# A change to a kernel

A Trainium2 kernel in raw Bass. Each change is traced through the code before it is run; then its result is given, and at the end why.

## The inputs

From the reference program:

~~~python
D_MODEL = 1024
BATCH = 1
SEQ = 256
DEPTH = 1
CHUNK = 64
PLE_DIM = 256
EPS = 1e-6
D_SGU = 1024
SGU_BLOCK = 128
SGU_HEADS = 8
SGU_HEAD_DIM = D_SGU // SGU_HEADS
D_CONV = 1024
CONV_WIDTH = 31
D_POOL = 1024
POOL_WINDOWS = (2, 4, 8, 16)
POOL_GROUPS = len(POOL_WINDOWS)
POOL_GROUP_DIM = D_POOL // POOL_GROUPS
N_BRANCH = 3
D_IN = 2 * D_SGU + 2 * D_CONV + D_POOL + N_BRANCH * D_MODEL
SPLITS = (2 * D_SGU, 2 * D_SGU + 2 * D_CONV, 2 * D_SGU + 2 * D_CONV + D_POOL)
D_FF = -(-8 * D_MODEL // (3 * 256)) * 256
DEPTH_2 = 2
N_MIXERS = 2
N_RET_LAYERS = (DEPTH_2 + 1) // 2
N_MLA_LAYERS = DEPTH_2 // 2
DN_ALPHA = (2.0 * DEPTH_2) ** 0.25
DN_BETA = (8.0 * DEPTH_2) ** -0.25
LN_EPS = 1e-5
ROPE_BASE = 10000.0
RET_HEADS = 4
RET_DK = D_MODEL // RET_HEADS
RET_DV = 2 * RET_DK
RET_HK = RET_HEADS * RET_DK
RET_HV = RET_HEADS * RET_DV
RET_IN = 2 * RET_HK + 2 * RET_HV
RET_CHUNK = 128
MLA_HEADS = 8
MLA_NOPE = 128
MLA_ROPE = 64
MLA_VDIM = 128
MLA_Q_RANK = 384
def setup_inputs(seed=0):
    out = dict(first_inputs(seed))
    for name, value in second_inputs(seed + 1).items():
        if name != "x":
            out[name + "_2"] = value
    return out
def setup_inputs(seed=0):
    import zlib
    import numpy as np
    out = dict(_drawn_inputs(seed))
    spreads = {}
    factors = {'g_sgu_v': 3.093,
     'b_sgu_v': 7.964,
     'b_dw': 3.241,
     'b_conv_ln': 7.104,
     'ret_gn_g_2': 8.0,
     'ret_gn_b_2': 8.0,
     'mla_q_norm_2': 8.0,
     'mla_kv_norm_2': 8.0,
     'peer_u_2': 2.939}
    for name, (base, spread) in spreads.items():
        noise = np.random.default_rng([zlib.crc32(name.encode()), seed]).standard_normal(out[name].shape)
        drawn = base * np.exp(spread * noise) if base else spread * noise
        out[name] = __import__('jax').numpy.asarray(drawn.astype(out[name].dtype))
    for name, factor in factors.items():
        out[name] = (out[name] * factor).astype(out[name].dtype)
    return out
~~~

## The kernel

This version passes the check below. Parts that the changes do not touch are left out, as marked.

~~~python
import math
from contextlib import ExitStack, contextmanager
import concourse.bass as bass
from concourse import mybir
FP32 = mybir.dt.float32
I32 = mybir.dt.int32
U32 = mybir.dt.uint32
ALU = mybir.AluOpType
ACT = mybir.ActivationFunctionType
AX = mybir.AxisListType
P = 128
D = 1024
S = 256
KT = D // P
TT = S // P
# ... lines 16 to 27 left out
HEADS, TOPK, NKEYS = 8, 16, 128
EXPERTS = NKEYS * NKEYS
LOWEST = -3.0e38
RING = 8
AHEAD = 3
UNITS = TT * HEADS
# ... lines 34 to 39 stand in the diff
PI_B = 0.0019350051879882812
PI_C = TWO_PI - PI_A - PI_B
ROUND = 1.5 * 2.0 ** 23
TILES = 16
SLOTS = 4
# ... lines 45 to 75 left out
    def __init__(self, eng, sem, plain=None):
        self.eng, self.sem, self.n, self.i, self.per, self.plain = eng, sem, 0, None, 0, plain
# ... lines 78 to 96 left out
class Turns:
# ... lines 98 to 105 left out
    def wait(self, sem, count):
        if self.i is None:
            if count > 0:
                self.eng.wait_ge(sem, count)
        else:
            self.eng.wait_ge(sem, count + self.i)
# ... lines 112 to 130 left out
def repeat(eng, times, *counters):
    with eng.Fori(0, times) as i:
        for c, per in counters:
            c.enter(i, per)
        yield i
    for c, _ in counters:
        c.leave(times)
def build(nc, stream, first_heads, ret_out_held, keys, cols, rows, x_cm, p_cm, sgu_wt, rcnt_in, positions, decay, uv0, uv1, out):
    ctx = ExitStack()
    with ctx:
        def sb(name, shape, dt=FP32):
            return ctx.enter_context(nc.sbuf_tensor(name, shape, dt))
        def sem(name):
            return ctx.enter_context(nc.semaphore(name))
        WR = sb("w_ring", [P, SLOTS, TILES, P])
        CO = sb("channel_vectors", [P, NCOL])
        RO = sb("row_vectors", [P, 2, D])
        IDENT = sb("ident", [P, P])
        ALPHA_I = sb("alpha_ident", [P, P])
# ... lines 150 to 160 left out
        SPATIAL = AR[:, 0:D]
# ... lines 162 to 168 left out
        VT = region(55, TT, D)
# ... lines 170 to 210 left out
        VM = region(34, TT, D)
# ... lines 212 to 216 left out
        G = region(0, RING, 2 * D)
        SCO = region(64, 2 * HEADS * TT, NKEYS)
        QT = region(80, 16)
        HTM = region(101, TT, D)
        MIX1 = region(72, 2, D)
        DG = region(109, RING, P)
# ... lines 223 to 244 left out
        HD = sb("dots", [P, RING])
# ... lines 246 to 255 left out
        AUX = [psum(f"aux{i}") for i in range(4)]
        SEVEN = {1: ACC[0], 6: ACC[1], 2: ACC[2], 7: ACC[3], 5: AUX[0], 4: AUX[1], 3: AUX[2]}
        def seven_results(unit):
            at = 25 if unit < FFN_IN else 55
            return [AR[:, (at + 2 * j) * S:(at + 2 * j) * S + SEVEN_UNITS[unit][2]] for j in range(4)]
        def seven_sums(unit, j):
# ... lines 262 to 269 stand in the diff
            return CO[:, COL[name] + k:COL[name] + k + n]
        w_full = [sem(f"w_full{i}") for i in range(SLOTS)]
        w_free = [sem(f"w_free{i}") for i in range(SLOTS)]
        acc_full = [sem(f"acc_full{i}") for i in range(BANKS)]
        acc_free = [sem(f"acc_free{i}") for i in range(BANKS)]
# ... lines 275 to 299 left out
        projected = sem("projected")
# ... lines 301 to 311 left out
        freq_act, freq_dve = sem("freq_act"), sem("freq_dve")
        iota_ready = sem("iota_ready")
        scores_ready, probs_ready = sem("scores_ready"), sem("probs_ready")
        y_ready, yn_ready = sem("y_ready"), sem("yn_ready")
# ... lines 316 to 321 stand in the diff
        idx_ready = sem("idx_ready")
        top_ready = sem("top_ready")
        exp_ready = sem("exp_ready")
        gathered = [sem(f"gathered{i}") for i in range(RING)]
# ... lines 326 to 331 left out
        def _(sp):
            for j in (0, 2):
                sp.dma_start(X0[:, 2 * j:2 * j + 2, :], x_cm[:, 2 * j:2 * j + 2, :]).then_inc(x_loaded[j], 16)
            for s in range(SLOTS):
                sp.dma_start(WR[:, s, :, :], stream[s]).then_inc(w_full[s], 16)
            groups = BLOCKS // SLOTS
            def send(g, s):
                sp.wait_ge(w_free[s], g + 1 if s == SLOTS - 1 else g)
                sp.dma_start(WR[:, s, :, :], stream[bass.ds(SLOTS * g + s, 1)].rearrange("o p a b -> p (o a) b")
                             if not isinstance(g, int) else stream[SLOTS * g + s]).then_inc(w_full[s], 16)
            with sp.Fori(1, HELD // SLOTS) as g:
                for s in range(SLOTS):
                    send(g, s)
            for s in range(HELD % SLOTS):
                send(HELD // SLOTS, s)
            sp.wait_ge(dots_ready, PEER_SLOTS)
            for s in range(HELD % SLOTS, SLOTS):
                send(HELD // SLOTS, s)
            with sp.Fori(HELD // SLOTS + 1, groups) as g:
                for s in range(SLOTS):
                    send(g, s)
            for s in range(BLOCKS % SLOTS):
                send(groups, s)
            for tt in range(TT):
                for c in range(2):
                    sp.wait_ge(tokens_normed, 2 * TT + 2 * tt + c + 1)
                    sp.dma_start(out[0, tt * P:(tt + 1) * P, c * 512:(c + 1) * 512],
                                 HTM[:, tt, c * 512:(c + 1) * 512]).then_inc(stored, 16)
            sp.wait_ge(stored, 16 * 2 * TT)
        @block.tensor
        def _(pe):
# ... lines 363 to 365 left out
            def tile(i, width=1):
                b, at = divmod(t[0], TILES)
                first = at == 0
                if first:
                    if i is None:
                        pe.wait_ge(w_full[b % SLOTS], 16 * (b // SLOTS + 1))
                    else:
                        pe.wait_ge(w_full[b % SLOTS], 16 * (b // SLOTS + 1) + i * 16)
                t[0] += width
                w = WR[:, b % SLOTS, at:at + width, :]
                return w, ((b - 1) % SLOTS if first else None)
            def entered(ins, slot):
                if slot is not None:
                    ins.then_inc(w_free[slot], 1)
            def seven_step(unit, j, x, split, x_there=None, split_there=None, bank_there=None, aux_there=None):
                _, steps, w = SEVEN_UNITS[unit]
                step = SEVEN_STEP0[unit] + j
                b, slot = tile(None, w // 32)
# ... lines 384 to 395 left out
                for at, q in enumerate(order):
# ... lines 397 to 406 left out
                    elif unit and j == 0:
# ... lines 408 to 410 left out
                    if at == 0:
                        entered(last, slot)
                    elif at == 6:
                        last.then_inc(steps_done, 1)
                    elif j == steps - 1:
                        last.then_inc(product_ended, 1)
            def turn_f(unit, half):
# ... lines 418 to 420 left out
                for c in range(2):
                    for tt in range(TT):
                        at = (2 * half + c) * P
                        last = nc.tensor.transpose(AUX[3][:, c * S + tt * P:c * S + (tt + 1) * P],
                                                   FTM[:, tt, at:at + P], IDENT[:, :])
                last.then_inc(f_turned, 1)
            def token_sums():
                n["folded"] += 1
                pe.wait_ge(folded, n["folded"])
                for tt in range(TT):
                    last = nc.tensor.matmul(AUX[3][:, tt * P:(tt + 1) * P], SC[:, 0, tt * P:(tt + 1) * P], ONES[:, :],
                                            start=True, stop=True)
                last.then_inc(sums_ready, 1)
            def output_tile(x, kt, half, i=None, ready=None):
                for k in range(kt):
                    if ready:
                        ready(k)
                    w, slot = tile(i)
                    last = nc.tensor.matmul(ring.bank()[:, half * S:(half + 1) * S], w[:, 0, :], x[:, k, :],
                                            start=(k == 0), stop=(k == kt - 1))
                    entered(last, slot)
                return last
            def pairs(x, kt, tiles, halves_ready=None, i=None):
                for o in range(tiles):
                    if o % 2 == 0:
                        ring.wait_free()
                    last = output_tile(x, kt, o % 2, i, halves_ready if o == 0 else None)
                    if o % 2 or o == tiles - 1:
                        ring.filled(last)
            def token_major(x, kt, chunks, i=None):
                for _ in range(chunks):
# ... lines 452 to 457 left out
                    for k in range(kt):
                        w, slot = tile(i, 4)
                        w = w.rearrange("p a b -> p (a b)")
                        for tt, bank in enumerate((b0, b1)):
                            last = nc.tensor.matmul(bank[:, :], x[:, k, tt * P:(tt + 1) * P], w,
                                                    start=(k == 0), stop=(k == kt - 1))
                            if tt == 0:
                                entered(last, slot)
                                if k == kt - 1:
                                    ring.filled(last)
                    ring.filled(last)
            def loop(fn, times, *args):
                t0 = t[0]
                with repeat(pe, times, (ring, BANKS)) as i:
                    fn(*args, i=i)
                assert t[0] - t0 == SLOTS * TILES
                t[0] = t0 + SLOTS * TILES * times
# ... lines 475 to 532 left out
            def sums_from(base):
                return lambda j: pe.wait_ge(split_pool, base + j + 1)
# ... lines 535 to 598 left out
            def turn_back(s):
                for k in (2 * s, 2 * s + 1):
                    for tt in range(TT):
                        at = (k % 2) * S + tt * P
                        last = nc.tensor.matmul(AUX[s][:, at:at + P], FO[:, 2 * tt + k // 4, k % 4 * P:(k % 4 + 1) * P],
# ... lines 604 to 622 left out
            for e in range(RET_HEADS):
                if e:
                    pe.wait_ge(banks_read, 7 * (VALUES + 1) + 4 + e)
                for mt in range(TT):
                    for d in range(2):
                        last = nc.tensor.matmul(AUX[(e + 3) % 4][:, mt * S:(mt + 1) * S],
# ... lines 629 to 634 left out
            def weigh(e):
                if e >= 2:
                    pe.wait_ge(yn_ready, 2 * (e - 1))
                for nt in range(TT):
                    for mt in range(TT):
                        last = nc.tensor.matmul(AUX[2 * (e % 2) + nt][:, :],
# ... lines 641 to 654 left out
            def project(x, kt, c, k, tt, b0, stop=False, start=None):
                q = c * kt + k - (8 if kt == 16 else 0)
# ... lines 657 to 659 left out
                else:
                    if tt == 0 and q % 4 == 0:
                        pe.wait_ge(w_full[b % SLOTS], 16 * (b // SLOTS + 1))
                    w = WR[:, b % SLOTS, q % 4 * 4:q % 4 * 4 + 4, :].rearrange("p a b -> p (a b)")
                return nc.tensor.matmul(AUX[2 * tt + c][:, :], x[:, k, tt * P:(tt + 1) * P], w,
                                        start=(k == 0) if start is None else start, stop=stop)
            def add_residual(c, tt, stop):
                for j in range(4):
                    last = nc.tensor.matmul(AUX[2 * tt + c][:, j * P:(j + 1) * P],
                                            X1[:, 4 * c + j, tt * P:(tt + 1) * P], ALPHA_I[:, :], start=False, stop=stop and j == 3)
# ... lines 670 to 680 left out
            for k in range(12):
# ... lines 682 to 684 left out
                if k == 8:
                    last.then_inc(w_free[(out0 - 1) % SLOTS], 1)
# ... lines 687 to 689 left out
            last.then_inc(w_free[out0 % SLOTS], 1)
# ... lines 691 to 695 left out
            for k in range(16):
                last = project(YG, 16, 1, k, 0, out0)
                if k == 0:
                    last.then_inc(w_free[(out0 + 1) % SLOTS], 1)
            add_residual(1, 0, True).then_inc(projected, 1)
# ... lines 701 to 709 left out
            def turn_tokens(tt, half, count, opens=False):
                pe.wait_ge(tokens_ready, count)
                ring.wait_free()
                for k in range(4):
                    at = (4 * half + k) * P
                    last = nc.tensor.transpose(ring.bank()[:, k * P:(k + 1) * P], HTM[:, tt, at:at + P], IDENT[:, :])
                    if opens and k == 0:
                        last.then_inc(slot_free, RING)
# ... lines 718 to 734 left out
            def peer(layer, x, kt, b0, lead, rest):
                uses = ring.n
                rest = list(rest)
                base = b0 + (2 if kt == 16 else 0)
                def some(count):
                    for _ in range(min(count, len(rest))):
                        c, k = rest.pop(0)
# ... lines 742 to 751 stand in the diff
                add_residual(1, 1, False).then_inc(residual_added, 1)
                turn_tokens(0, 0, 4 * layer + 1, True)
                turn_tokens(0, 1, 4 * layer + 2)
                pe.wait_ge(early_loaded, 32 * (layer + 1))
# ... lines 756 to 762 left out
                pe.wait_ge(keys_loaded, 16 * (layer + 1))
# ... lines 764 to 767 left out
                some(1)
                turn_queries()
                some(1)
                ring.wait_stored(uses + 6)
                key_scores(1, (0,))
# ... lines 773 to 779 stand in the diff
                turn_queries()
                ring.wait_stored(uses + 9)
                key_scores(2, (0,))
                turn_tokens(1, 0, 4 * layer + 3)
                turn_tokens(1, 1, 4 * layer + 4)
                for c in range(2):
# ... lines 786 to 797 stand in the diff
                    ring.wait_free()
                w, slot = tile(None)
                k, half = s % KT, s // KT
                last = nc.tensor.matmul(ring.bank()[:, half * S:(half + 1) * S], w[:, 0, :], X0[:, k, :],
                                        start=(k == 0), stop=(k == KT - 1))
                entered(last, slot)
                if s == TOPK - 1:
                    ring.filled(last)
# ... lines 806 to 818 stand in the diff
                            if 3 <= s < 7:
                                early_step(head, 1, 2 * s - 6)
                                early_step(head, 1, 2 * s - 5)
                            elif s == 8:
                                turn_queries()
                            elif s == 10:
                                ring.wait_stored(ring.n - 1)
# ... lines 826 to 834 stand in the diff
                pe.wait_ge(tokens_normed, 2 * tt + half + 1)
                ring.wait_free()
                for k in range(4):
                    at = (4 * half + k) * P
# ... lines 839 to 845 stand in the diff
            ring.wait_stored(ring.n - 4)
            ring.wait_stored(ring.n - 3)
            def need_h(k):
                if k < KT // 2:
# ... lines 850 to 853 left out
            square_sums(kt=3)
            pairs(X1, KT, 1)
            square_sums(SC[:, 3:5, :], kt=2, half=1)
# ... lines 857 to 865 left out
            def score(e):
                if e >= 2:
                    pe.wait_ge(mla_exp, 2 * (e - 1))
                for qt in range(TT):
                    o = AUX[e % 2][:, qt * S:(qt + 1) * S]
# ... lines 871 to 874 left out
            def turn_probs(e):
# ... lines 876 to 878 left out
                for kt in range(TT):
                    for qt in range(TT):
                        at = kt * S + qt * P
                        last = nc.tensor.transpose(AUX[2 + e % 2][:, at:at + P], PS[:, 2 * e + qt, kt * P:(kt + 1) * P],
                                                   IDENT[:, :])
                last.then_inc(mla_turned, 1)
            def weigh_values(e):
# ... lines 886 to 888 left out
                for kt in range(TT):
                    last = nc.tensor.matmul(ring.bank()[:, (e % 2) * S:(e % 2 + 1) * S], VM[:, kt, e * P:(e + 1) * P],
                                            PTT[:, (2 * e + kt) % 8, :], start=(kt == 0), stop=(kt == 1))
# ... lines 892 to 903 left out
            for j in range(3):
                ring.wait_stored(ring.n - 4 + j)
                for c in range(2):
                    if j == 0 and c == 0:
                        project(OM, KT, 0, 0, 0, out1).then_inc(w_free[(out1 - 1) % SLOTS], 1)
# ... lines 909 to 917 left out
            add_residual(1, 0, True).then_inc(projected, 1)
# ... lines 919 to 922 left out
        def _(pool):
            chain = Chain(pool, pool_chain)
            link = chain.link
# ... lines 926 to 929 left out
            link(nc.gpsimd.affine_select(out=IDENT[:, :], in_=IDENT[:, :], pattern=[[-1, P]],
                                         compare_op=ALU.is_equal, fill=0.0, base=0, channel_multiplier=1))
            link(nc.gpsimd.memset(ALPHA_I[:, :], ALPHA))
            nc.gpsimd.affine_select(out=ALPHA_I[:, :], in_=ALPHA_I[:, :], pattern=[[-1, P]],
                                    compare_op=ALU.is_equal, fill=0.0, base=0,
                                    channel_multiplier=1).then_inc(ident_ready, 1)
            link(nc.gpsimd.iota(IOTAI[:, :], pattern=[[1, TOPK]], base=0, channel_multiplier=0))
# ... lines 937 to 996 left out
            nc.gpsimd.iota(DIFI, pattern=[[-P, 2], [1, S]], base=0, channel_multiplier=-1).then_inc(iota_ready, 1)
# ... lines 998 to 1002 left out
            for layer in range(2):
                if layer:
# ... lines 1005 to 1007 left out
                uv = (uv0, uv1)[layer]
                free0 = layer * (RING + PEER_SLOTS)
                with pool.Fori(0, UNITS // 2) as i:
                    for par in range(2):
# ... lines 1012 to 1024 stand in the diff
        def _(act):
            chain = Chain(act, act_chain)
            link = chain.link
            ring = Turns(act, acc_full, acc_free, ACC, waits_passed)
# ... lines 1029 to 1066 left out
            with repeat(act, 2, (ring, BANKS)):
# ... lines 1068 to 1106 left out
            for k in range(4):
                act.wait_ge(merged_turned, k + 1)
                nc.scalar.activation(MERGED[:, 2 * k:2 * k + 2, :], halves(AUX[(k + 3) % 4]), ACT.Copy)\
# ... lines 1110 to 1130 left out
            def store_f(unit, half):
                act.wait_ge(f_turned, 2 * unit + half + 1)
                k = 4 * unit + 2 * half
                nc.scalar.activation(F[:, k:k + 2, :], halves(AUX[3]), ACT.Copy).then_inc(f_stored, 1)
# ... lines 1135 to 1181 left out
            with repeat(act, 2, (ring, BANKS)) as i:
# ... lines 1183 to 1199 left out
            def peer(layer):
# ... lines 1201 to 1209 left out
                def store_tile_scores(head, tt):
                    ring.wait_full()
                    ring.release(nc.scalar.activation(
                        SCO[:, 2 * HEADS * tt + 2 * head:2 * HEADS * tt + 2 * head + 2, :],
                        ring.bank()[:, 0:2 * P].rearrange("p (c n) -> p c n", c=2), ACT.Copy))
                    ring.wait_stored(ring.n - 1)
                    act.sem_inc(head_scored, 1)
                def store_scores(head):
# ... lines 1218 to 1222 left out
                    act.sem_inc(head_scored, 1)
# ... lines 1224 to 1227 left out
                units0, n0 = layer * UNITS, layer * PEER_SLOTS
                def exps(par, unit, i):
                    act.wait_ge(top_ready, unit if i is None else unit + i * 2)
                    nc.scalar.activation(EX[:, par, :], T16[:, :], ACT.Exp, bias=NM[:, 0:1],
                                         accum_out=ES[:, par:par + 1]).then_inc(exp_ready, 1)
                def slot_weights(unit, s, i):
                    par, slot = unit % 2, s % RING
                    step = lambda a, k: a if i is None else a + i * k
                    act.wait_ge(dots_ready, step(n0 + unit * TOPK + s + 1, 2 * TOPK))
                    link(nc.scalar.activation(DG[:, slot, :], IDENT[:, :], ACT.Gelu, scale=HD[:, slot:slot + 1]))
                    if s == 0:
                        act.wait_ge(gates_ready, step(units0 + unit + 1, 2))
                    nc.scalar.activation(DG[:, slot, :], DG[:, slot, :], ACT.Copy,
                                         scale=GT[:, par, s:s + 1]).then_inc(diag_ready, 1)
                root(RT)
                act.wait_ge(residual_added, layer + 1)
                act.dma_start(X1W, first_heads[EARLY * layer + 2]).then_inc(third_loaded, 16)
# ... lines 1245 to 1247 left out
                store_early(0, 0)
                store_turned(0, 0)
                ring.n += 1
                store_early(1, 0)
# ... lines 1252 to 1257 stand in the diff
                store_tile_scores(2, 0)
# ... lines 1259 to 1267 stand in the diff
                        if 1 <= unit <= HEADS - AHEAD and s == 3:
                            store_scores(unit + AHEAD - 1)
                        if unit >= HEADS - AHEAD:
                            head = unit - (HEADS - AHEAD)
                            if s == 7:
                                store_early(head, 1)
                            elif s == 9:
                                store_turned(head, 1)
                            elif s == 11:
                                store_tile_scores(head, 1)
                with repeat(act, HEADS // 2 - 1, (chain, 2 * TOPK)) as i:
                    for unit in (HEADS, HEADS + 1):
                        for s in range(TOPK):
                            slot_weights(unit, s, i)
                            if s == 0:
                                exps(1 - unit % 2, units0 + unit + 2, i)
                for unit in (UNITS - 2, UNITS - 1):
                    for s in range(TOPK):
                        slot_weights(unit, s, None)
                        if s == 0 and unit == UNITS - 2:
                            exps(1 - unit % 2, units0 + unit + 2, None)
                        if s == TOPK // 2 and unit == UNITS - 2:
                            root(RT)
                        if layer == 0 and unit == UNITS - 1 and s in (5, 8):
                            store_output(0, s // 3 - 1)
                root(RT)
                if layer == 0:
# ... lines 1295 to 1339 left out
            def probs_exp(e):
                act.wait_ge(mla_max, e + 1)
                for qt in range(TT):
                    nc.scalar.activation(PS[:, 2 * e + qt, :], AUX[e % 2][:, qt * S:(qt + 1) * S], ACT.Exp,
                                         bias=MX[:, e, qt:qt + 1], scale=MLA_SCALE,
                                         accum_out=SU[:, e, qt:qt + 1]).then_inc(mla_exp, 1)
            for e in range(MLA_HEADS + 3):
                if e < MLA_HEADS:
                    probs_exp(e)
                if 0 <= e - 2 < MLA_HEADS:
                    act.wait_ge(mla_turned, e - 1)
                    nc.scalar.activation(PTT[:, (2 * e - 4) % 8:(2 * e - 4) % 8 + 2, :], halves(AUX[2 + e % 2]), ACT.Copy)\
# ... lines 1352 to 1358 left out
        def _(dve):
            chain = Chain(dve, dve_chain, waits_passed)
            link, link_alone = chain.link, chain.link_alone
# ... lines 1362 to 1374 left out
            def rstd(half, width, eps):
                sums_done()
                rooted(RS[:, :], v.tensor_scalar(RS[:, :], AUX[3 - half][:, 0:S], 1.0 / width, eps,
# ... lines 1378 to 1386 left out
            def centre(x):
                sums_done()
                link(v.tensor_scalar(MU[:, :], AUX[3][:, 0:S], 1.0 / D, None, ALU.mult))
# ... lines 1390 to 1392 left out
            def layer_scale(x, eps):
                rstd(0, D, eps)
# ... lines 1395 to 1400 left out
            rstd(0, D, EPS)
            for k in (0, KT // 2):
                rms_apply(X1, X0, "g_mix_pre", k, k + KT // 2).then_inc(input_ready, 1)
            def combine(unit, j):
# ... lines 1405 to 1407 left out
                dve.wait_ge(w_full[b % SLOTS], 16 * (b // SLOTS + 1))
                if step >= 2:
                    dve.wait_ge(steps_done, step - 1)
                x = WR[:, b % SLOTS, at:at + tiles, :].rearrange("p a b -> p (a b)")
# ... lines 1412 to 1437 left out
            def taps(j, between={}):
                for k in range(CONV):
                    if k in between:
                        chain.wait_back(0)
                        combine(0, between[k])
                    for c in range(2):
# ... lines 1444 to 1448 left out
                        else:
                            chain.wait_back(1)
                            chain.step(v.scalar_tensor_tensor(CV[:, j + c, :], at, w, CV[:, j + c, :], ALU.mult, ALU.add))
                chain.wait_back(0)
# ... lines 1453 to 1729 left out
            def peer(layer):
                ring.n += 4
                dve.wait_ge(iota_ready, 1)
                scored = (HEADS + 2) * layer
                units0, n0 = layer * UNITS, layer * PEER_SLOTS
                def settle(i):
                    chain.wait_back(0)
                    if i is not None:
                        dve.sem_inc(waits_passed, 1)
                def piece(p, unit, i):
                    par = unit % 2
                    if p == 0:
                        at = SCO[:, 2 * unit:2 * unit + 2, :] if i is None else SCO[:, bass.ds(2 * unit + i * 4, 2), :]
                        chain.step(v.tensor_copy(SK, at))
                    elif p == 1:
                        settle(i)
                        v.max(M16[:, 0, 0:8], SK[:, 0, :])
                        chain.step(v.max(M16[:, 1, 0:8], SK[:, 1, :]))
                    elif p == 2:
# ... lines 1749 to 1751 left out
                    elif p == 3:
                        v.match_replace(SL[:, 0, :], M16[:, 0, 0:8], SK[:, 0, :], LOWEST)
                        chain.step(v.match_replace(SL[:, 1, :], M16[:, 1, 0:8], SK[:, 1, :], LOWEST))
                    elif p == 4:
                        settle(i)
                        v.max(M16[:, 0, 8:16], SL[:, 0, :])
                        chain.step(v.max(M16[:, 1, 8:16], SL[:, 1, :]))
                    elif p == 5:
# ... lines 1760 to 1762 left out
                        chain.step(v.tensor_tensor(CA[:, 0, :].rearrange("p (a b) -> p a b", b=TOPK),
                                                   M16[:, 0, :][:, :, None].broadcast_to([P, TOPK, TOPK]),
                                                   M16[:, 1, :][:, None, :].broadcast_to([P, TOPK, TOPK]), ALU.add))
                    elif p == 6:
                        settle(i)
                        chain.step(v.max(T16[:, 0:8], CA[:, 0, :]))
                    elif p == 7:
                        settle(i)
                        v.max_index(P16[:, 0:8], T16[:, 0:8], CA[:, 0, :])
                        chain.step(v.match_replace(CB[:, 0, :], T16[:, 0:8], CA[:, 0, :], LOWEST))
                    elif p == 8:
                        settle(i)
                        v.max(T16[:, 8:16], CB[:, 0, :])
                        chain.step(v.tensor_copy(IF16[:, :, :], I16[:, :, :]))
                    elif p == 9:
                        settle(i)
                        v.max_index(P16[:, 8:16], T16[:, 8:16], CB[:, 0, :])
                        chain.step(v.tensor_scalar(NM[:, :], T16[:, 0:1], -1.0, None, ALU.mult))
                    elif p == 10:
# ... lines 1782 to 1784 left out
                        chain.step(v.tensor_scalar(AB[:, 1, :], P16[:, :], 15, None, ALU.bitwise_and))
                    elif p == 11:
                        settle(i)
                        chain.step(v.tensor_copy(ABF[:, :, :], AB[:, :, :]))
                    elif p == 12:
                        settle(i)
                        chain.step(v.tensor_tensor(
# ... lines 1792 to 1794 left out
                    elif p == 13:
                        settle(i)
                        oh = OH[:, :, :].rearrange("p c (k a) -> p c k a", a=TOPK)
                        chain.step(v.tensor_tensor(
                            oh, oh, IF16[:, :, :][:, :, None, :].broadcast_to([P, 2, TOPK, TOPK]), ALU.mult))
                    elif p == 14:
# ... lines 1801 to 1803 left out
                        chain.step(v.reciprocal(ES[:, par:par + 1], ES[:, par:par + 1]))
                    elif p == 15:
                        settle(i)
                        v.scalar_tensor_tensor(EIDX[:, par, :], EI[:, 0, :], float(NKEYS), EI[:, 1, :], ALU.mult,
                                               ALU.add).then_inc(idx_ready, 2)
                        if i is not None:
                            back = n0 + layer + 1 + (unit - 1) * TOPK
                            dve.wait_ge(diag_ready, back + i * 2 * TOPK)
                        elif unit >= 2:
                            dve.wait_ge(diag_ready, n0 + layer + 1 + (unit - 1) * TOPK)
                        v.tensor_scalar(GT[:, par, :], EX[:, par, :], ES[:, par:par + 1], None, ALU.mult)\
                         .then_inc(gates_ready, 1)
                PIECE_STEPS = 14
# ... lines 1817 to 1833 left out
                def first_search():
# ... lines 1835 to 1842 left out
                    chain.step(last)
# ... lines 1844 to 1856 left out
                    chain.step(last)
# ... lines 1858 to 1865 left out
                    dve.wait_ge(exp_ready, units0 + 1)
                    link(v.reciprocal(ES[:, 0:1], ES[:, 0:1]))
                    v.tensor_scalar(GT[:, 0, :], EX[:, 0, :], ES[:, 0:1], None, ALU.mult).then_inc(gates_ready, 1)
                def slot_dots(tt, unit, s, i):
# ... lines 1870 to 1876 stand in the diff
                        slot_dots(tt, unit, s, i)
                        if s < PIECES - CARRIED:
                            if unit + 1 < UNITS:
                                piece(CARRIED + s, unit + 1, i)
                        elif unit + 2 < UNITS:
                            if s == PIECES - CARRIED and tt == 0:
                                need = scored + unit + 2
                                dve.wait_ge(head_scored, need if i is None else need + i * 2)
                                if i is not None:
                                    dve.sem_inc(waits_passed, 1)
                            piece(s - (PIECES - CARRIED), unit + 2, i)
                        elif unit == UNITS - 2 and s - 6 in (0, 1, 2, 4, 5, 6):
                            output_piece((0, 1, 2, 4, 5, 6).index(s - 6), 0)
                def output_piece(p, tt):
                    if p == 0:
                        if layer:
                            dve.wait_ge(rows_loaded, 64)
                        dve.wait_ge(slot_free, layer * (RING + PEER_SLOTS) + RING + (tt + 1) * HEADS * TOPK)
                    norm_piece(p, tt, RO if layer else None, tokens_normed)
                def norm_piece(p, tt, vectors, done):
                    if p == 0:
                        for c in range(2):
                            last = v.bn_stats(BN[:, c, :], AUX[2 * tt + c][:, :])
                        chain.step(last)
                    elif p == 1:
                        chain.wait_back(0)
# ... lines 1903 to 1905 left out
                    elif p == 2:
                        if vectors is not None:
                            for c in range(2):
                                last = v.scalar_tensor_tensor(HTM[:, tt, c * 512:(c + 1) * 512], AUX[2 * tt + c][:, :],
                                                              MV[:, 0:1], vectors[:, 0, c * 512:(c + 1) * 512],
                                                              ALU.subtract, ALU.mult)
                            chain.step(last)
                    elif p == 3:
                        dve.wait_ge(root_ready, n["roots"])
                        chain.step(v.reciprocal(RT[:, :], RT[:, :]))
                    else:
                        c = p - 4
                        chain.wait_back(0)
                        o = HTM[:, tt, c * 512:(c + 1) * 512]
# ... lines 1920 to 1922 left out
                        else:
                            v.tensor_scalar(o, AUX[2 * tt + c][:, :], MV[:, 0:1], RT[:, 0:1], ALU.subtract,
                                            ALU.mult).then_inc(done, 1)
                def mixer_norm(tt):
                    dve.wait_ge(projected, TT * layer + tt + 1)
                    for p in range(6):
                        norm_piece(p, tt, MIX1 if layer else RO, tokens_ready)
                dve.wait_ge(rows_loaded, 32 + 32 * layer)
                mixer_norm(0)
                ring.wait_full()
                first_search()
# ... lines 1934 to 1943 stand in the diff
                    for unit in (HEADS, HEADS + 1):
                        unit_dots(1, unit, i)
                unit_dots(1, UNITS - 2, None)
                for s in range(TOPK):
                    slot_dots(1, UNITS - 1, s, None)
                for p in range(6):
                    output_piece(p, 1)
                ring.n += 9 - 1 + 2 * (HEADS - EARLY) + 3 * EARLY
# ... lines 1952 to 1992 left out
            def probs_max(e):
                dve.wait_ge(mla_scored, e + 1)
                link(v.tensor_reduce(MX[:, e, :], halves(AUX[e % 2]), AX.X, ALU.max))
# ... lines 1996 to 2012 left out
def _cm(n_tiles, kt):
    return [(k, n) for n in n_tiles for k in range(kt)]
def _tm(n_tiles, kt):
    return [(k, n) for c in range(0, len(n_tiles), 4) for k in range(kt) for n in n_tiles[c:c + 4]]
def _sevens(kt, first, second):
    return [(2 * j + k, n) for j in range(kt // 2) for k, cols in ((0, first), (0, second), (1, second), (1, first))
            for n in cols]
def _layout(inputs):
# ... lines 2021 to 2036 left out
    for unit in seq(FFN_UNITS):
# ... lines 2038 to 2072 left out
    for i in range(2 * EARLY):
        layer, head = divmod(i, EARLY)
        for j, a in enumerate(_tiles(f("peer_w_q_2")[layer], [(k, 2 * head + c) for k in seq(8) for c in seq(2)])):
# ... lines 2076 to 2099 left out
    return {
        "stream": stream, "first_heads": first_heads, "ret_out_held": ret_out_held,
        "keys": f("peer_sub_keys_2").reshape(2, 2 * HEADS, NKEYS, P).transpose(0, 3, 1, 2), "cols": cols, "rows": rows, "x_cm": cm(f("x")[0]), "p_cm": cm(f("p")[0, 0]),
# ... lines 2103 to 2119 left out
~~~

## The check

Each version is built for the chip and then run in the instruction-level simulator with its race detector on. The run must end, and the outputs must be finite and agree with the reference within bounds. A version can fail by a data race, a semaphore race, a deadlock, NaN or inf, wrong values, a read of memory that it has not written, or a refusal by the build. The simulator fills memory that was never written with NaN and refuses most reads of bytes that still belong to an earlier tile. The race detector takes semaphore waits and drains, with what follows from them, as order. Queue order serves between TensorE's matmuls and transposes, except in the row-tile case below; on another engine it does not order a compute instruction's write after an earlier compute instruction's read, whatever the distance. It also counts as data races, when nothing orders them, two engines on one PSUM bank and 32-partition quadrant, reads included; two matmuls from different row tiles of one tiling mode into one bank and quadrant; and two Pool instructions in which different Q7 cores both read or both write the same 16 partitions, the cores being counted from each operand's start partition. A wait on an engine's compute instruction covers its earlier compute instructions. Most reads of SBUF or PSUM bytes last written under another tensor's name are refused, padding included.

## Change 1, to the kernel above

~~~diff
--- before.py
+++ after.py
@@ -34,6 +34,7 @@
 PEER_SLOTS = UNITS * TOPK
 PIECES = TOPK
 EARLY = 3
+FIRST = 4
 CARRIED = 10
 TWO_PI = 2.0 * math.pi
 PI_A = 6.28125
@@ -262,8 +263,8 @@
             w = SEVEN_UNITS[unit][2]
             t = QW[:, (SEVEN_STEP0[unit] + j) % 2, :, :].rearrange("p a b -> p (a b)")
             return t[:, 0:2 * w], t[:, 0:w], t[:, w:2 * w], t[:, 1024:1024 + w], t[:, 1536:1536 + w]
-        def row(s):
-            return (s + 2) % RING
+        def row(layer, s):
+            return s if layer else (2, 3, 4, 5, 7, 0, 1, 6)[s]
         def halves(bank):
             return bank[:, :].rearrange("p (a t) -> p a t", a=2)
         def col(name, k=0, n=1):
@@ -316,6 +317,7 @@
         mla_scored, mla_max, mla_exp, mla_prob = sem("mla_scored"), sem("mla_max"), sem("mla_exp"), sem("mla_prob")
         mla_turned, mla_probs_cm = sem("mla_turned"), sem("mla_probs_cm")
         waits_passed = sem("waits_passed")
+        rows_left = sem("rows_left")
         keys_loaded = sem("keys_loaded")
         rotated, packed_even, packed_odd = sem("rotated"), sem("packed_even"), sem("packed_odd")
         head_scored = sem("head_scored")
@@ -742,10 +744,12 @@
                         last = project(x, kt, c, k, 1, b0, (c, k) not in rest and all(c != other for other, _ in rest),
                                        start=False if kt == 16 else None)
                         q = c * kt + k - (kt if kt == 16 else 0)
-                        if q % 4 == 3 and 0 <= q < 15:
+                        if kt == 16 and (c, k) in ((1, 15), (0, 3), (0, 7)):
+                            last.then_inc(rows_left, 1)
+                        elif not rest:
+                            last.then_inc(projected, 1)
+                        elif q % 4 == 3 and 0 <= q < 15:
                             last.then_inc(w_free[(base + q // 4) % SLOTS], 1)
-                        if not rest:
-                            last.then_inc(projected, 1)
                 for c, k in lead:
                     project(x, kt, c, k, 1, b0)
                 add_residual(0, 1, False)
@@ -773,7 +777,11 @@
                 some(len(rest))
                 pe.wait_ge(tokens_ready, 4 * layer + 2)
                 for c in range(2):
-                    nc.tensor.matmul(AUX[c][:, :], ALPHA_I[:, :], HTM[:, 0, c * 512:(c + 1) * 512], start=True, stop=False)
+                    last = nc.tensor.matmul(AUX[c][:, :], ALPHA_I[:, :], HTM[:, 0, c * 512:(c + 1) * 512], start=True, stop=False)
+                if kt == 16:
+                    last.then_inc(w_free[(base + 1) % SLOTS], 1)
+                for s in range(FIRST):
+                    weigh_slot(layer, 0, s, layer * (PEER_SLOTS + 1) + 1 + s + 1)
                 pe.wait_ge(third_loaded, 16 * (layer + 1))
                 for k in range(KT):
                     early_step(2, 0, k)
@@ -786,12 +794,12 @@
                     nc.tensor.matmul(AUX[2 + c][:, :], ALPHA_I[:, :], HTM[:, 1, c * 512:(c + 1) * 512], start=True, stop=False)
                 ring.wait_stored(uses + 11)
                 ring.wait_stored(uses + 12)
-            def weigh_slot(tt, s, count, closes=False):
+            def weigh_slot(layer, tt, s, count, closes=False):
                 pe.wait_ge(diag_ready, count)
                 slot = s % RING
                 for c in range(2):
                     last = nc.tensor.matmul(AUX[2 * tt + c][:, :], DG[:, slot, :],
-                                            G[:, row(slot), D + c * 512:D + (c + 1) * 512], start=False, stop=closes)
+                                            G[:, row(layer, slot), D + c * 512:D + (c + 1) * 512], start=False, stop=closes)
                 last.then_inc(slot_free, 1)
             def query_step(s):
                 if s == 0:
@@ -806,13 +814,15 @@
             def experts(layer):
                 base = layer * (PEER_SLOTS + 1) + 1
                 for u in range(HEADS):
-                    for s in range(TOPK):
-                        weigh_slot(0, s, base + u * TOPK + s + 1, u == HEADS - 1 and s == TOPK - 1)
+                    for s in range(0 if u else FIRST, TOPK):
+                        weigh_slot(layer, 0, s, base + u * TOPK + s + 1, u == HEADS - 1 and s == TOPK - 1)
                         if 1 <= u <= HEADS - AHEAD and s == 2:
                             ring.wait_stored(ring.n - 1)
                             key_scores(u + AHEAD - 1)
                         if u < HEADS - AHEAD:
-                            for k in range(3) if u and s == 2 else () if u and s < 2 else (s,):
+                            two = 2 * (s - FIRST)
+                            for k in range(3) if u and s == 2 else () if u and s < 2 else \
+                                    (two, two + 1) if u == 0 and s < 2 * FIRST else (s,):
                                 query_step(k)
                         else:
                             head = u - (HEADS - AHEAD)
@@ -826,9 +836,9 @@
                                 key_scores(head, (1,))
                 with pe.Fori(0, HEADS - 1) as i:
                     for s in range(TOPK):
-                        weigh_slot(1, s, base + HEADS * TOPK + s + 1 + i * TOPK)
+                        weigh_slot(layer, 1, s, base + HEADS * TOPK + s + 1 + i * TOPK)
                 for s in range(TOPK):
-                    weigh_slot(1, s, base + (UNITS - 1) * TOPK + s + 1, s == TOPK - 1)
+                    weigh_slot(layer, 1, s, base + (UNITS - 1) * TOPK + s + 1, s == TOPK - 1)
                     if layer == 0 and s in (3, 6):
                         turn_output(0, s // 3 - 1)
             def turn_output(tt, half):
@@ -839,7 +849,7 @@
                     last = nc.tensor.transpose(ring.bank()[:, k * P:(k + 1) * P], HTM[:, tt, at:at + P], IDENT[:, :])
                 ring.filled(last)
             peer(0, YG, 16, out0, [(1, 0), (1, 1)],
-                 [(1, k) for k in range(2, 8)] + [(0, k) for k in range(8)] + [(1, k) for k in range(8, 16)])
+                 [(1, k) for k in range(8, 16)] + [(0, k) for k in range(8)] + [(1, k) for k in range(2, 8)])
             experts(0)
             turn_output(1, 0)
             turn_output(1, 1)
@@ -1012,13 +1022,15 @@
                         for s in range(TOPK):
                             n = par * TOPK + s
                             pool.wait_ge(slot_free, free0 + n + 1 + i * 2 * TOPK)
-                            if par == 0 and s == RING // 2:
+                            if par == 0 and layer == 0 and 4 <= s < RING - 1:
+                                pool.wait_ge(rows_left, s - 3)
+                            if par == 0 and s == RING - 1:
                                 pool.wait_ge(projected, TT * (layer + 1))
                             if s % 8 == 0:
                                 pool.wait_ge(idx_ready, 2 * (layer * UNITS + par) + s // 8 + 1 + i * 4)
                             pool.sem_inc(waits_passed, 1)
                             pool.indirect_dma_start(
-                                G[:, row(s), :], None, uv,
+                                G[:, row(layer, s % RING), :], None, uv,
                                 bass.IndirectOffsetOnAxis(ap=EIDX[:, par, s:s + 1], axis=0),
                             ).then_inc(gathered[s % RING], 16)
         @block.scalar
@@ -1252,6 +1264,8 @@
                 store_turned(1, 0)
                 store_tile_scores(1, 0)
                 exps(0, units0 + 1, None)
+                for s in range(FIRST):
+                    slot_weights(0, s, None)
                 root(RT)
                 store_early(2, 0)
                 store_turned(2, 0)
@@ -1259,9 +1273,9 @@
                 store_tokens(1, 0)
                 store_tokens(1, 1)
                 for unit in range(HEADS):
-                    for s in range(TOPK):
+                    for s in range(0 if unit else FIRST, TOPK):
                         slot_weights(unit, s, None)
-                        if s == 0:
+                        if s == (0 if unit else FIRST):
                             exps(1 - unit % 2, units0 + unit + 2, None)
                         if 1 <= unit <= HEADS - AHEAD and s == 1:
                             store_queries(unit + AHEAD - 1)
@@ -1870,7 +1884,7 @@
                     slot, n = s % RING, n0 + unit * TOPK + s
                     landed = 16 * (n // RING + 1)
                     dve.wait_ge(gathered[slot], landed if i is None else landed + i * 16 * (2 * TOPK // RING))
-                    v.scalar_tensor_tensor(G[:, row(slot), 0:D], G[:, row(slot), 0:D], 1.0, HTM[:, tt, :], ALU.mult, ALU.mult,
+                    v.scalar_tensor_tensor(G[:, row(layer, slot), 0:D], G[:, row(layer, slot), 0:D], 1.0, HTM[:, tt, :], ALU.mult, ALU.mult,
                                            accum_out=HD[:, slot:slot + 1]).then_inc(dots_ready, 1)
                 def unit_dots(tt, unit, i):
                     for s in range(TOPK):
@@ -1934,10 +1948,20 @@
                 dve.wait_ge(head_scored, scored + 1)
                 for p in range(CARRIED):
                     piece(p, 1, None)
+                for s in range(FIRST):
+                    slot_dots(0, 0, s, None)
                 mixer_norm(1)
                 dve.wait_ge(tokens_ready, 4 * layer + 4)
-                with repeat(dve, HEADS // 2, (chain, 2 * PIECE_STEPS)) as i:
-                    for unit in range(2):
+                pieces = [(p, 1) for p in range(CARRIED, PIECES)] + [(p, 2) for p in range(CARRIED)]
+                for s in range(FIRST, TOPK):
+                    slot_dots(0, 0, s, None)
+                    for p, unit in pieces[2 * (s - FIRST):][:2] if s < 2 * FIRST else pieces[s:s + 1]:
+                        if (p, unit) == (0, 2):
+                            dve.wait_ge(head_scored, scored + 2)
+                        piece(p, unit, None)
+                unit_dots(0, 1, None)
+                with repeat(dve, HEADS // 2 - 1, (chain, 2 * PIECE_STEPS)) as i:
+                    for unit in (2, 3):
                         unit_dots(0, unit, i)
                 dve.wait_ge(head_scored, scored + HEADS + 2)
                 with repeat(dve, HEADS // 2 - 1, (chain, 2 * PIECE_STEPS)) as i:
~~~

### Trace

**Step 1. Hunks.**
- `FIRST = 4` is new. `row` takes the layer: slots 0..7 map to G rows 2,3,4,5,7,0,1,6 on layer 0 and to 0..7 on layer 1. It was 2,3,4,5,6,7,0,1.
- Semaphore `rows_left` is new.
- `some`: three matmuls increment `rows_left`; `projected` and `w_free` become alternatives.
- `peer` on PE: `w_free[base+1]` moves to an ALPHA matmul, and four `weigh_slot` calls go before `early_step(2, ...)`.
- `experts`: unit 0 starts at slot 4, with query steps doubled up.
- `rest` of layer 0 is reordered.
- Pool: new waits at slots 4..7.
- ACT: four `slot_weights` before `root(RT)`; the unit 1 `exps` moves to s=4.
- DVE: four dots before `mixer_norm(1)`; units 0 and 1 are peeled off, leaving three trips.

**Step 2. Row coverage.** Both maps are permutations of 0..7. Pool uses `row(layer, s % RING)`; PE and DVE pass `slot = s % RING`. The three engines agree, and s=15 does not overrun the tuple. Every printed `weigh_slot` caller has the new argument.

**Step 3. Stream slots.** In `some`, for kt=16, q=k when c=1 and q<0 when c=0. The old releases were (1,3), (1,7), (1,11) for base, base+1, base+2; base+3 goes free at the next stream tile's `entered`. In the new order (1,11) frees base+2, (1,3) frees base, and (1,7) is last, so it takes `projected` and skips `w_free`. Is base+1 lost? No: `last.then_inc(w_free[(base + 1) % SLOTS], 1)` follows on the second ALPHA matmul, later in PE order. (1,15) had no release before either, since 15<15 is false.

Can SP starve PE because base goes free late? The printed stream reads after this begin at `query_step(0)` in `experts`, behind all these releases. Each slot has its own semaphore and still gets one increment per block.

For kt=8 the `elif` would drop a release only if the last pair had q of 3, 7 or 11. Layer 1's list is left out; with (1,7) last, q=15 and nothing changes.

**Step 4. Accumulation.** `rest` still has 22 entries: 8+8+6. `start=False` holds for all, and lead (1,0) has already started the c=1 bank. Stop for c=0 falls on (0,7), when only c=1 pairs remain; for c=1 it falls on (1,7). The sums are complete when `projected` rises.

**Step 5. Early rows on layer 0.** `rows_left` becomes 1 at (1,15), 2 at (0,3), 3 at (0,7). Pool waits `rows_left, s - 3`: slot 4 (row 7) needs 1, slot 5 (row 0) needs 2, slot 6 (row 1) needs 3, slot 7 (row 6) needs `projected` 2. One row is 2048 floats: eight 256-column YG tiles, or four 512-column weight tiles. Releases after k=8..15, after the first four held weights, after the next four, and after k=2..7 fit YG in rows 6 and 7 and held weights in rows 0 and 1.

The placement lines of YG and the held weights are left out. The second chunk-0 half for tt=1 is not in `rest`, so it must run earlier on PE, which the later matmul's increment covers. All three increments come from PE in one order, and later trips find the waits already met.

**Step 6. Layer 1 rows.** Slots 0..6 now take rows 0..6 without `projected`. Are rows 0, 1 and 6 still read? Pool waits on `slot_free`, opened by `turn_tokens(0, 0, ..., True)`, and on `idx_ready`; both follow `mixer_norm(0)`, which waits for the tt=0 projection. PE's earlier attention work is therefore finished. What remains is OM for tt=1, eight units or one row in size. Its placement is left out; row 7, gated at slot 7, would fit. This stays unproved from the printed lines.

**Step 7. First four slots, order.** DVE: `first_search` gives indices and gates; pieces 0..9 of unit 1 follow; then dots 0..3 wait on `gathered`. HTM tt=0 was written by DVE earlier, and the gathered wait descends from `idx_ready`, which came after that write. ACT: `exps(0, ...)`, then weights 0..3 on `dots_ready` and `gates_ready`. PE weighs after the ALPHA seed of AUX[0] and AUX[1]; `mixer_norm(1)` reads AUX[2] and AUX[3], so the banks differ.

Cycle? PE waits for ACT, ACT for DVE, DVE for Pool slots 0..3; these need only the opening 8 of `slot_free` and indices. The second `projected` is issued before PE's new waits. `root(RT)` comes after ACT's four weights, as `mixer_norm(1)` comes after DVE's four dots. The chain closes without a loop.

**Step 8. Diag counts.** PE waits `layer * (PEER_SLOTS + 1) + 1 + s + 1`, the same number as `base + s + 1`. The extra increment per layer has its source left out. If it came between ACT's fourth weight and the old loop, PE would need 5 with 4 present and would stall. DVE's own `n0 + layer + 1` treats it as preceding the weights; nothing printed puts it late.

**Step 9. DVE peeling.** Sixteen pieces: indices 0..7 in pairs at s=4..7, then 8..15 singly at s=8..15. (0,2) is index 6, at s=7, behind `head_scored` scored+2, the old number; ACT raises it before its unit loop. Piece 14 of unit 1 is index 4, at s=6; ACT issues those `exps` after weight 4, which needs dots 5 only. Unit 1 waits at piece 15 of unit 2 for n0+layer+1+16, all of unit 0. Trip 0 starts at unit 2 with head count scored+4; the last trip covers units 6 and 7, and 7 needs scored+9, as before. `landed` advances 64 per trip for 32 dots over 8 slots. Each peeled unit leaves the chain count consistent with 28 steps per trip.

**Step 10. PE and ACT remainder.** Query steps in unit 0 are (0,1),(2,3),(4,5),(6,7) at s=4..7, then 8..15: each once. Reuse of DG and HD at s=8 follows `slot_free` from slot 0's weigh, then gather, dots, gelu. DG occupies units 109..112, outside HTM (101..108), QT (80..95) and SCO (64..79); other regions are left out, but the heads used again for tt=1 already coexist with DG.

**Step 11. Weighing.** No printed line yields a failure. The riskiest new access is the layer 1 gather into rows 0, 1 and 6 ahead of `projected`, with the layer 0 early rows next. Printed lines close the latter's semaphore order (`pool.wait_ge(rows_left, s - 3)`), and the former's only up to OM's place. Should either placement differ, a data race is the likely form. The forecast is a pass.

Verdict before the run: it passes the check (chance of passing: 77 in 100).

### Result

The version passed the check. It also gave the right result on a Trainium2 chip.

## Why change 1 passed

A near version deadlocked:

~~~text
DeadlockException: Deadlock detected!
simulate(): machine quiescent with 63 timeline(s) still parked — deadlock:
  core 0 I-10075: parked on SemWait { wait: SyncWait { sync_type: semaphore, id: 204, ant_name: Some("gathered3"), wait_mode: sem_ge_imm, wait_value: Some(64), wait_reg: None }, receive_overhead_ns: 7 }
  core 0 I-11929: parked on SemWait { wait: SyncWait { sync_type: semaphore, id: 106, ant_name: Some("w_free2"), wait_mode: sem_ge_reg, wait_value: None, wait_reg: Some("SP_SP___fori_58_i_snap_61") }, receive_overhead_ns: 0 }
[cut]
~~~

From that version to this one:

~~~diff
--- before.py
+++ after.py
@@ -778,5 +778,7 @@
                 pe.wait_ge(tokens_ready, 4 * layer + 2)
                 for c in range(2):
-                    nc.tensor.matmul(AUX[c][:, :], ALPHA_I[:, :], HTM[:, 0, c * 512:(c + 1) * 512], start=True, stop=False)
+                    last = nc.tensor.matmul(AUX[c][:, :], ALPHA_I[:, :], HTM[:, 0, c * 512:(c + 1) * 512], start=True, stop=False)
+                if kt == 16:
+                    last.then_inc(w_free[(base + 1) % SLOTS], 1)
                 for s in range(FIRST):
                     weigh_slot(layer, 0, s, layer * (PEER_SLOTS + 1) + 1 + s + 1)
~~~

The likeliest break was the stream slot release in `some`. With `kt == 16` and `c == 1`, `q` equals `k`. The old order ended at (1,15), where `q` is 15 and `0 <= q < 15` gives no release. The new order ends at (1,7), where `q` is 7. There `elif not rest` takes the `projected` increment and skips `last.then_inc(w_free[(base + q // 4) % SLOTS], 1)`, so `base + 1` loses its only release for that block. The added `last.then_inc(w_free[(base + 1) % SLOTS], 1)` restores it on a later ALPHA matmul; a TensorE increment there covers the earlier reads of the block.

The near version lacks only that release. Its message shows SP parked on `w_free2` in a loop; it prints no count, but the missing increment would leave that slot one short. That slot 2 is `(base + 1) % SLOTS` is likely, since `out0` is not printed.

The other wait, `gathered3` at 64, fits `landed` for n = 27, unit 1, s = 11. Likely PE ran out of tiles, `slot_free` stopped rising and Pool gathered no more. At n = 27 `dots_ready` cannot reach 256, which places SP in its first Fori.

The deciding rule comes from the code: `send` waits for one `w_free` increment per block of a slot. In the kernel before the change, the release and the `projected` increment stood under two separate `if`s, so neither could displace the other, and the order ending at (1,15) never asked for both on one matmul.

The trace in hindsight. The forecast was right. Step 3 decided it: it found that (1,7) "takes `projected` and skips `w_free`", asked whether `base+1` was lost, and closed it with the ALPHA matmul's increment, the exact line the near version lacks. 

Steps 5 and 6 rested on left-out lines: where YG, the held weights and OM lie against rows 0, 1, 6 and 7. Step 8 likewise assumed the place of the extra `diag_ready` increment. The pass, with the race detector on, settles these doubts for the simulator's checks, and the chip run gave the right result. The printed lines still do not show the placements.

To carry over. When a list of matmuls that carry semaphore increments is reordered, recheck which item is now last and whether an if/elif chain drops its slot release; count one release per streamed block.
